# A change to a kernel

A Trainium2 kernel in raw Bass. Each change is traced through the code before it is run; then its result is given, and at the end why.

## The inputs

From the reference program:

~~~python
D_MODEL = 1024
BATCH = 1
SEQ = 256
DEPTH = 2
GRID_W = 64
HEAD_DIM = 128
ATTN_WIDTH = D_MODEL
N_HEADS = ATTN_WIDTH // HEAD_DIM
N_KV_HEADS = 2
GROUP = N_HEADS // N_KV_HEADS
KV_WIDTH = N_KV_HEADS * HEAD_DIM
Q_BLOCK = 128
ROPE_THETA = 10000.0
ROPE_HALF = HEAD_DIM // 2
POOL_WINDOWS = (2, 4, 8, 16)
N_POOL_GROUPS = 4
POOL_WIDTH = D_MODEL // 2
POOL_GROUP_DIM = POOL_WIDTH // N_POOL_GROUPS
IN_COLS = ATTN_WIDTH + 2 * KV_WIDTH + POOL_WIDTH + 2 * D_MODEL
N_PEER_HEADS = 8
PEER_QUERY_DIM = 512
SUBKEY_DIM = PEER_QUERY_DIM // 2
N_KEYS = 128
N_EXPERTS = N_KEYS * N_KEYS
PEER_TOPK = 16
TOKEN_BLOCK = 128
N_ADA = 6
EPS = 1e-6
CTX_LEN = 256
N_HEADS_2 = 16
HEAD_DIM_2 = D_MODEL // N_HEADS_2
D_FF = 2816
N_MIXERS = 2
NA_KH_MAX = 8
NA_KW = 16
NA_QC = 16
NA_KBW = 2 * NA_KW
CONV_W = 3
ROPE_BASE = 10000.0
N_MOD = 9
N_NA_LAYERS = (DEPTH + N_MIXERS - 1) // N_MIXERS
N_CONV_LAYERS = DEPTH // N_MIXERS
DN_ALPHA = (2.0 * DEPTH) ** 0.25
LN_EPS = 1e-6
def setup_inputs(seed=0):
    out = dict(first_inputs(seed))
    for name, value in second_inputs(seed + 1).items():
        if name != "x":
            out[name + "_2"] = value
    return out
def setup_inputs(seed=0):
    import zlib
    import numpy as np
    out = dict(_drawn_inputs(seed))
    spreads = {}
    factors = {'ada_b': 3.935,
     'norm_mix_w': 3.745,
     'q_norm_w': 8.0,
     'k_norm_w': 8.0,
     'pool_scale': 4.09,
     'norm_ffn_w': 2.795,
     'ctx_2': 200.0,
     'ada_b_2': 4.44,
     'na_rpb_2': 64.0,
     'c_ctx_2': 8.0}
    for name, (base, spread) in spreads.items():
        noise = np.random.default_rng([zlib.crc32(name.encode()), seed]).standard_normal(out[name].shape)
        drawn = base * np.exp(spread * noise) if base else spread * noise
        out[name] = jnp.asarray(drawn.astype(out[name].dtype))
    for name, factor in factors.items():
        out[name] = (out[name] * factor).astype(out[name].dtype)
    return out
~~~

## The kernel

This version passes the check below. Parts that the changes do not touch are left out, as marked.

~~~python
from collections import namedtuple
import numpy as np
import concourse.bass as bass
from concourse import mybir
from concourse.alu_op_type import AluOpType as ALU
F32 = mybir.dt.float32
F32R = mybir.dt.float32r
U32 = mybir.dt.uint32
ACT = mybir.ActivationFunctionType
AX = mybir.AxisListType
P = 128
D = 1024
KT = D // P
T = 256
TT = T // P
DEPTH = 2
GRID_W = 64
EPS = 1e-6
HEADS, KV_HEADS, HEAD_DIM = 8, 2, 128
# ... lines 20 to 22 left out
ROW_UNITS = 12
# ... lines 24 to 26 left out
HEADS2, HEAD_DIM2 = 16, 64
# ... lines 28 to 73 left out
def plan():
# ... lines 75 to 102 left out
    add("na_o", KT, True)
# ... lines 104 to 130 left out
    for name, units, split, source, groups in rows:
        before = ROW_UNITS if name.startswith("w_in") else 0
        out[name] = Stage(name, units, split, source, place[name, 0], s, r, g - before)
# ... lines 134 to 146 left out
def operands_made():
# ... lines 148 to 151 left out
    order += [(name, KT) for name in ("ffn.0.0", "ffn.0.0.x", "kv_ctx", "qkv", "na_o", "ffn.0.1", "ffn.1.0", "conv_in",
# ... lines 153 to 158 left out
BOUNDARIES = ("na_o", "ffn.0.1", "ffn.1.0", "conv_o", "ffn.1.1")
NORM_OF = {"na_o": (0, 1), "ffn.0.1": (0, 2), "ffn.1.0": (1, 0), "conv_o": (1, 1), "ffn.1.1": (1, 2)}
def column_places():
    at, out = 0, {}
# ... lines 163 to 166 left out
TABLES = [("ident", P), ("iota", P), ("cos1", T), ("sin1", T), ("inv_count", POOL_GROUPS * T),
          ("cos2", T), ("sin2", T), ("cos2_q", T), ("sin2_q", T), ("swap2", P), ("mask", GRID_W)]
def table_places():
    at, out = 0, {}
# ... lines 171 to 182 left out
        self.at = {}
    def __call__(self, name, k=1):
        self.at[name] = self.at.get(name, 0) + k
        return self.at[name]
def build(nc, ctx, stream, columns, tables, x_in, ctx_in, rpb, c_rows, norm_rows, head_rows, h_spill, c_spill, gate_spill, out):
    stages, order, place, spans, folded_units, fold_at, _ = plan()
    fold_after = folds_after()
    made = operands_made()
# ... lines 191 to 194 left out
    def sem(name):
        return ctx.enter_context(nc.semaphore(name))
    X = sb("X", [P, KT, T])
    XHL = sb("XHL", [P, KT, 2, T], F32R)
    XH, XL = XHL[:, :, 0, :], XHL[:, :, 1, :]
# ... lines 200 to 214 left out
    c_rows_at = side[:, 0:2 * D]
    c_query = side[:, 0:D].rearrange("p (n w) -> p n w", w=D // 2)
# ... lines 217 to 222 left out
    ident = sb("ident", [P, P])
# ... lines 224 to 229 left out
        at = 72 * DEPTH if side else 72 * l
# ... lines 231 to 235 left out
    c_kept = sb("c_kept", [P, 2, D // 2])
    small = sb("small", [P, 64])
    UNREAD = 62
    XT = X[:, :, :].rearrange("p k t -> p (k t)").rearrange("p (n w) -> p n w", w=D)
# ... lines 240 to 243 left out
    def stat(at, n=1):
        return small[:, at:at + n]
    TOTAL, LOCAL, SPREAD, APART, BETWEEN, MEAN, VARIANCE, DEVIATION, INVERSE, OFFSET = (0, 4, 8, 12, 14, 16, 18, 20, 22, 24)
    banks = [ctx.enter_context(nc.psum_tensor(f"bank{i}", [P, 512], F32)) for i in range(8)]
    def A(at, n):
        return arena[:, at:at + n]
    def tiles(at, n, w=T):
# ... lines 251 to 254 left out
        at = col_at[name][0]
# ... lines 256 to 265 left out
    QUERY, SCORES, REPL, CAND, CREPL, EQ, PICK = 0, 8192, 12288, 14336, 16384, 18432, 20480
    VALS, IDXU, IDXF = 22528, 22784, 23040
    TOPV, TOPU, TOPA, TOPB, TMPU = 23296, 23424, 23552, 23680, 24192
    CHOICES = 24320
    CANDIDATES = 4 * TOPK + 4 * (TOPK - 4)
    DECODE, DECODED = 25088, 25088 + 5 * P
    CTX, BIAS, X2, TAB2, RMS2 = 0, 2048, 10240, 14336, 16128
# ... lines 273 to 278 stand in the diff
    GATED, SQUARED = 12288, 14336
    X2HL = in_arena("X2HL", [P, KT, 2, T], X2, F32R)
    first_pair = (XH, XL, XHL[:, :, :, :].rearrange("p k two t -> p k (two t)"))
    second_pair = (X2HL[:, :, 0, :], X2HL[:, :, 1, :], X2HL[:, :, :, :].rearrange("p k two t -> p k (two t)"))
    pool_pair = (in_arena("pool_h", [P, POOL_GROUPS, T], POOLX, F32R)[:, :, :],
                 in_arena("pool_l", [P, POOL_GROUPS, T], POOLX + POOL_GROUPS * T, F32R)[:, :, :])
    merged_pair = (in_arena("merged_h", [P, KT, T], MERGED, F32R)[:, :, :],
# ... lines 286 to 292 left out
    def heads_of(at, tt, keys=False):
        first = at + tt * TOKEN_HEADS
        return A(first + D, KV_HEADS * HEAD_DIM) if keys else A(first, D)
# ... lines 296 to 304 left out
    c_experts = tiles(SUMS + D, 2, D // 2)
    unread_experts, unread_ffn = tiles(SUMS, 2, D // 2), tiles(QT, 2, D // 2)
    token_sums = tiles(SUMS, TT, D)
# ... lines 308 to 313 left out
    def norm_row(n, which, half):
        at = NORM_ROWS[n] + D * which + HALF * half
# ... lines 316 to 342 left out
    xh_ready = sem("xh_ready")
    xl_ready = sem("xl_ready")
# ... lines 345 to 348 left out
    dve_step = sem("dve_step")
# ... lines 350 to 356 left out
    swapped = sem("swapped")
    roped = sem("roped")
    gates_sig = sem("gates_sig")
    scores_ready = sem("scores_ready")
    negmax_ready = sem("negmax_ready")
    exp_done = sem("exp_done")
    probs_ready = sem("probs_ready")
# ... lines 364 to 369 stand in the diff
    sum_turned = sem("sum_turned")
    route_scores = sem("route_scores")
    route_evacuated = sem("route_evacuated")
    top_shifted = sem("top_shifted")
    top_exp = sem("top_exp")
    choices_ready = sem("choices_ready")
# ... lines 376 to 432 left out
    def ctx_tile_at(j, late):
        k, rest = divmod(j - late - CTX_FROM, 3)
# ... lines 435 to 440 left out
    def _(sp):
# ... lines 442 to 454 left out
        sp.dma_start(c_kept[:, :, :], c_rows[0, :, :].rearrange("p (n w) -> p n w", w=D // 2)).then_inc(c_loaded, 16)
# ... lines 456 to 515 left out
    def _(pool):
        pool.dma_start(X[:, :, :], x_in).then_inc(x_loaded, 16)
        pool.dma_start(cols[:, :], columns).then_inc(prepared, 16)
        pool.dma_start(ident[:, :], tables[:, tab_at["ident"][0]:tab_at["ident"][0] + P]).then_inc(prepared, 16)
        pool.dma_start(iota[:, :], tables[:, tab_at["iota"][0]:tab_at["iota"][0] + P]).then_inc(prepared, 16)
        pool.memset(mean_d[:, :], 1.0 / D).then_inc(constants_set, 1)
# ... lines 522 to 525 left out
        for n in range(2):
            pool.dma_start(c_rows_at[:, n * D:(n + 1) * D], c_rows[1 + n, :, :]).then_inc(rows_loaded, 16)
        for l in range(DEPTH):
            if l:
                pool.wait_ge(xl_ready, made["w_in.1"])
                pool.dma_start(c_query, c_spill[0, :, :].rearrange("p (n w) -> p n w", w=D // 2))\
                    .then_inc(query_c_loaded, 16)
                pool.dma_start(c_experts, c_spill[0, :, :].rearrange("p (n w) -> p n w", w=D // 2))\
# ... lines 534 to 538 left out
            if l == 0:
                pool.wait_ge(c_ready, 2)
                for n in range(2):
                    pool.dma_start(c_spill[n, :, :], c_rows_at[:, n * D:(n + 1) * D]).then_inc(c_stored, 16)
                pool.wait_ge(c_stored, 32)
            else:
                pool.wait_ge(folded, folds_by("fold1.1", 47))
                pool.dma_start(c_kept[:, :, :], c_spill[1, :, :].rearrange("p (n w) -> p n w", w=D // 2))\
# ... lines 547 to 553 left out
        for k in range(KT):
            if k >= 2:
                pool.wait_ge(xl_ready, made["ffn.0.0"] - KT + k - 1)
            pool.dma_start(HS[:, k % 2, :], ctx_in[:, k, :]).then_inc(ctx_staged[k % 2], 16)
        pool.wait_ge(xl_ready, made["ffn.0.0"])
        pool.wait_ge(gate_done, KEYS * DEPTH)
        pool.dma_start(c_ffn, c_spill[0, :, :].rearrange("p (n w) -> p n w", w=D // 2)).then_inc(ffn_c_loaded, 16)
# ... lines 561 to 563 left out
        for qb in range(TT):
            for r2 in range(2):
                row = 2 * qb + r2
                dst = arena[64 * r2:64 * r2 + 64, BIAS + qb * HEADS2 * T:BIAS + (qb + 1) * HEADS2 * T]
                pool.dma_start(dst.rearrange("p (h r) -> p h r", h=HEADS2),
# ... lines 569 to 571 left out
        for n, name in enumerate(("ffn.0.0.x", "qkv")):
            pool.wait_ge(xl_ready, made[name])
# ... lines 574 to 580 left out
        def load_gate(n, name=None, units=(0, 0)):
# ... lines 582 to 584 left out
            for part, k in enumerate(units):
# ... lines 586 to 588 left out
                pool.dma_start(A(GATE_SPREAD, D)[:, at], gate_spill[n:n + 1, at].broadcast_to([P, HALF]))\
                    .then_inc(gate_loaded, 16)
        def load_norm(n, name, units):
            for part, k in enumerate(units):
                beside(name, k)
                which, quarter = divmod(part, 4)
                at = slice(T * quarter, T * (quarter + 1))
                pool.dma_start(A(NORM_ROWS[n] + D * which, D)[:, at],
# ... lines 597 to 609 left out
    def _(act):
# ... lines 611 to 613 left out
        def hi(st, k, i=0, per=0):
            s, q = st.s + k, place[st.name, k]
            for half in range(2):
# ... lines 617 to 620 left out
                act.activation(wh[:, n % 4, :], raw[:, q % 4, HALF * half:HALF * (half + 1)],
                               ACT.Copy).then_inc(hi_ready, 1)
# ... lines 623 to 654 left out
        def second_part(at):
            def evacuate(k, bank, released):
                act.activation(arena[:, bass.ds(at + k * T, T)], bank[:, T:2 * T], ACT.Copy).then_inc(parts_copied, 1)
            return evacuate
        def to_arena(at, func=ACT.Copy, scale=1.0):
# ... lines 660 to 663 left out
        def pairs(st, nin, func, hooks=None, then=None, opened=False):
# ... lines 665 to 673 left out
            def second_parts(j):
# ... lines 675 to 679 left out
                act.activation(AG[:, j % 2, :], banks[4 + (st.g + j) % 2][:, T:2 * T], ACT.Copy).then_inc(parts_copied, 1)
                group_done(st, j * per if j else 1)
                act.activation(AP_[:, j % 2, :], banks[6 + (st.g + j) % 2][:, T:2 * T], ACT.Copy).then_inc(parts_copied, 1)
# ... lines 683 to 719 left out
        def operand(ks, source, shift=None, pair=first_pair):
            for k in ks:
                act.wait_ge(m_ready, seen("m_ready"))
                if shift is None:
                    act.activation(pair[0][:, k, :], source[:, k, :], ACT.Copy).then_inc(xh_ready, 1)
                else:
                    act.activation(pair[0][:, k, :], source[:, k, :], ACT.Identity, bias=shift(k)).then_inc(xh_ready, 1)
# ... lines 727 to 734 left out
        def take_table(func):
            act.activation(small[:, UNREAD:UNREAD + 1], eps[:, 0:1], func)
        def token_root(bank, func, dst, updates=0):
# ... lines 738 to 741 left out
        def copy_sum(st):
            for half in range(2):
                sum_closed(act, st, half)
                act.activation(token_sums[:, 0, HALF * half:HALF * (half + 1)], banks[half][:, :],
                               ACT.Copy).then_inc(sum_copied[0], 1)
# ... lines 747 to 753 left out
        for l in range(DEPTH):
# ... lines 755 to 770 left out
            def normed_heads(tt, heads):
                for h in heads:
                    source = banks[6 + tt][:, (h - HEADS) * P:(h - HEADS + 1) * P] if h >= HEADS else \
                        banks[2 * tt + h // 4][:, (h % 4) * P:(h % 4 + 1) * P]
                    act.activation(A(PROJ + tt * TOKEN_HEADS + h * P, P), source, ACT.Copy,
# ... lines 776 to 788 left out
            for tt in range(TT):
                square_heads(tt, banks[6 + tt], D, KV_HEADS * HEAD_DIM)
            for tt in range(TT):
                act.activation(A(VN, 2 * T).rearrange("p (g n w) -> p g n w", g=KV_HEADS, w=P)[:, :, tt, :],
                               banks[6 + tt][:, T:2 * T].rearrange("p (g w) -> p g w", w=P),
                               ACT.Copy).then_inc(first_values, 1)
# ... lines 795 to 809 left out
            for c in range(5):
                act.wait_ge(head_turned, 5 * l + c + 1)
                act.activation(A(ROPED + 512 * c, 512), banks[TURN_BANKS[c]][:, :], ACT.Copy).then_inc(roped, 1)
# ... lines 813 to 819 left out
            def exps(h):
# ... lines 821 to 823 left out
                for qb in range(TT):
                    if hh >= 2:
                        act.wait_ge(transposed, hh - 1)
                    act.activation(A(PR + (h % 2) * 512 + qb * T, T), banks[HEAD_BANKS[h % 4]][:, qb * T:(qb + 1) * T],
                                   ACT.Exp, bias=small[:, o + 2 + qb:o + 3 + qb], scale=softmax_scale,
                                   accum_out=small[:, o + 4 + qb:o + 5 + qb]).then_inc(exp_done, 1)
# ... lines 830 to 835 left out
            for h in range(HEADS):
                hh = l * HEADS + h
                act.wait_ge(transposed, hh + 1)
                if hh >= 2:
                    act.wait_ge(pv_done, hh - 1)
                act.activation(A(PT + (h % 2) * 512, 512), banks[6 + h % 2][:, :], ACT.Copy).then_inc(pt_copied, 1)
                if h + 2 < HEADS:
                    exps(h + 2)
                act.wait_ge(pv_done, hh + 1)
                act.activation(XH[:, h, :], banks[2 + h % 2][:, 0:T], ACT.Copy).then_inc(xh_ready, 1)
# ... lines 846 to 860 left out
            for c in range(4):
                if c == 3:
                    hi(U, 0)
                for tt in range(TT):
# ... lines 865 to 868 left out
                    act.activation(A(SCORES + tt * LISTS * KEYS + c * 512, 512), banks[6 + tt][:, :],
                                   ACT.Copy).then_inc(route_evacuated, 1)
            def row_highs(j, i=0):
# ... lines 872 to 874 left out
                act.activation(AH[:, j % 2, :], AP_[:, j % 2, :], ACT.Copy).then_inc(row_high, 1)
            first = l * BATCHES
            for u in range(KEYS):
# ... lines 878 to 882 left out
                for b in batches_of(u):
                    act.wait_ge(unweighted_ready, first + b + 1)
                    act.wait_ge(onehots_free, first + b + 1)
                    for n in range(BATCH):
                        t = BATCH * b + n
                        last = act.activation(by_weight[:, b % 2, n * P:(n + 1) * P], unweighted[:, n * P:(n + 1) * P],
                                              ACT.Copy, scale=routed[:, 2, t:t + 1])
# ... lines 890 to 894 left out
                for b in batches_of(u - 2):
# ... lines 896 to 898 left out
                    act.activation(A(b * HOT, HOT), banks[b % 2][:, :], ACT.Copy).then_inc(gate_banks_free, 1)
# ... lines 900 to 910 left out
            for j in range(2 + unrolled // 4 * 4, KEYS):
# ... lines 912 to 914 left out
                if k is not None:
                    act.wait_ge(m_ready, seen("m_ready"))
                    act.activation(XH[:, k, :], HS[:, k % 2, :], ACT.Copy).then_inc(xh_ready, 1)
# ... lines 918 to 921 left out
        ctx_tiles, modul, rms = tiles(CTX, KT), tiles(TMP, KT), A(RMS2, T)
# ... lines 923 to 929 left out
        def order_gate(n):
            act.wait_ge(gate_loaded, 32 * (n + 1))
            act.activation(A(GATE_ROW, D).rearrange("p (k w) -> p k w", w=P),
                           A(GATE_SPREAD, D).rearrange("p (w k) -> p k w", k=KT), ACT.Copy).then_inc(gate_ready, 1)
        def token_statistics(n):
# ... lines 935 to 939 left out
            act.activation(stat(DEVIATION, TT), stat(VARIANCE, TT), ACT.Sqrt, bias=eps[:, 0:1],
                           scale=1.0 / D).then_inc(deviation_ready, 1)
        def boundary(n):
            token_statistics(n)
            act.wait_ge(inverse_ready, n + 1)
            part = XT[:, 0, T:D]
            act.activation(part, part, ACT.Identity, bias=stat(OFFSET), scale=stat(INVERSE)).then_inc(normed_first, 1)
            def round_tile(k):
# ... lines 948 to 951 left out
                act.activation(XH[:, k, :], modul[:, k, :], ACT.Copy).then_inc(xh_ready, 1)
# ... lines 953 to 973 left out
        def values(st, tokens):
            group_done(st, st.units - 1)
            for tt in range(TT):
                for half in range(2):
                    act.activation(A(VNAT + (tokens + tt) * D + HALF * half, HALF), banks[2 * tt + half][:, :],
                                   ACT.Copy).then_inc(v_ready, 1)
# ... lines 980 to 997 left out
        product(st, None, 16, 24, then=stages["na_o"])
        values(st, 0)
        before = DEPTH * HEADS
        def exps2(n):
            act.wait_ge(negmax_ready, before + n + 1)
            if n >= 2:
                act.wait_ge(transposed, before + 2 * (n - 2) + 2)
            o = 8 * (n % 4)
            for i in range(2):
                act.activation(A(PR2 + (n % 2) * 1024 + i * 512, 512), banks[PAIR_BANKS[n % 2] + i][:, :], ACT.Exp,
# ... lines 1008 to 1014 stand in the diff
        for n in range(HEADS2):
            for i in range(2):
                act.wait_ge(transposed, before + 2 * n + i + 1)
                if n >= 2:
                    act.wait_ge(pv_done, before + n - 1)
                act.activation(A(PT2 + (n % 2) * 1024 + i * 512, 512), banks[2 + i][:, :],
# ... lines 1021 to 1029 stand in the diff
        product(stages["na_o"], then=stages["ffn.0.1"], both=True)
        boundary(0)
        pairs(stages["ffn.0.1"], 2, ACT.Silu, {18: lambda: order_gate(1)}, then=stages["ffn.1.0"], opened=True)
        take_table(ACT.Sqrt)
        hi(stages["ffn.1.0"], 1)
        boundary(1)
        pairs(stages["ffn.1.0"], 2, ACT.Silu, {18: lambda: order_gate(2)}, then=stages["conv_in"], opened=True)
# ... lines 1037 to 1053 left out
    def _(dve):
        seen = Seen()
        steps = Steps()
        tt_op = dve.tensor_tensor
        MUL, ADD, SUB = ALU.mult, ALU.add, ALU.subtract
# ... lines 1059 to 1062 left out
        def lo(st, k, i=0, per=0):
            s, q = st.s + k, place[st.name, k]
            for half in range(2):
                n = 2 * s + half
                dve.wait_ge(hi_ready, n + 1 + 2 * per * i)
                tt_op(wl[:, n % 4, :], raw[:, q % 4, HALF * half:HALF * (half + 1)], wh[:, n % 4, :].bitcast(F32),
                      SUB).then_inc(lo_ready, 1)
            if (st.name, k) in fold_after:
                fold(st.name, *fold_after[st.name, k])
        def fold(host, name, n):
            q = place[name, n]
            if name == "fold2":
                l, at = divmod(n, 72)
# ... lines 1076 to 1084 left out
            unit = raw[:, q % 4, :].rearrange("p (n w) -> p n w", w=D // 2)
# ... lines 1086 to 1130 left out
        def pairs(st, nin, combine, hooks=None, then=None, opened=False):
# ... lines 1132 to 1148 left out
            def middle(j, i, body):
# ... lines 1150 to 1166 left out
                tt_op(AL[:, j % 2, :], AP_[:, j % 2, :], AH[:, j % 2, :].bitcast(F32), SUB).then_inc(act_ready, 1)
# ... lines 1168 to 1198 left out
        def rest(ks, source, shift=None, pair=first_pair):
            for k in ks:
                dve.wait_ge(xh_ready, seen("xh_ready"))
                high = pair[0][:, k, :].bitcast(F32)
                if shift is None:
                    tt_op(pair[1][:, k, :], source[:, k, :], high, SUB).then_inc(xl_ready, 1)
                else:
                    dve.scalar_tensor_tensor(pair[1][:, k, :], source[:, k, :], shift(k), high, ADD,
                                             SUB).then_inc(xl_ready, 1)
# ... lines 1208 to 1240 left out
        def stream_sum(st, factor, view, semaphore):
            for half in range(2):
                sum_closed(dve, st, half)
                dve.tensor_copy(token_sums[:, 1, HALF * half:HALF * (half + 1)], banks[2 + half][:, :])\
                   .then_inc(sum_copied[1], 1)
            for k in range(KT):
                if k % 2 == 0:
                    dve.wait_ge(sum_turned, seen("sum_turned"))
                dve.scalar_tensor_tensor(view[:, k, :], turned_sum(k), factor(k), view[:, k, :], MUL,
                                         ADD).then_inc(semaphore, 1)
        def rest_of_head(k):
            dve.wait_ge(xh_ready, seen("xh_ready"))
            tt_op(XL[:, k, :], banks[6 + k % 2][:, 0:T], XH[:, k, :].bitcast(F32), SUB).then_inc(xl_ready, 1)
        def modulation(l, base, n, side):
            return second_mod(l, base + 8 * n, base + 8 * (n + 1), side)
        def operand_coefficients(l, base, side, weight, bias=None):
            step(dve.tensor_scalar(coef[:, 0, :], modulation(l, base, 1, side), 1.0, None, ADD))
            settle()
            if bias is not None:
                step(tt_op(coef[:, 1, :], column(bias, 0, KT), coef[:, 0, :], MUL))
                settle()
                step(tt_op(coef[:, 1, :], coef[:, 1, :], modulation(l, base, 0, side), ADD))
# ... lines 1263 to 1270 left out
        for l in range(DEPTH):
# ... lines 1272 to 1402 left out
            tt_op(pm, pm, u, SUB).then_inc(pool_ready, 1)
# ... lines 1404 to 1414 left out
            def maxes(h):
# ... lines 1416 to 1418 left out
                step(dve.reduce_max(small[:, o:o + 2], banks[HEAD_BANKS[h % 4]][:, :].rearrange("p (q k) -> p q k", q=TT), AX.X))
                settle()
                dve.tensor_scalar(small[:, o + 2:o + 4], small[:, o:o + 2], -softmax_scale, None, MUL)\
                   .then_inc(negmax_ready, 1)
            def normalise(h):
                hh = l * HEADS + h
                o = (h % 4) * 8
                dve.wait_ge(exp_done, 2 * (hh + 1))
                step(dve.reciprocal(small[:, o + 6:o + 8], small[:, o + 4:o + 6]))
                settle()
                for qb in range(TT):
                    p = A(PR + (h % 2) * 512 + qb * T, T)
                    dve.tensor_scalar(p, p, small[:, o + 6 + qb:o + 7 + qb], None, MUL).then_inc(probs_ready, 1)
# ... lines 1432 to 1452 left out
            for h in range(HEADS):
# ... lines 1454 to 1457 left out
                dve.wait_ge(xh_ready, seen("xh_ready"))
                tt_op(XL[:, h, :], banks[2 + h % 2][:, 0:T], XH[:, h, :].bitcast(F32), SUB).then_inc(xl_ready, 1)
# ... lines 1460 to 1483 left out
            for tt in range(TT):
# ... lines 1485 to 1544 left out
                tt_op(tiles(RW, PEER_HEADS, TOPK), topv, topv[:, :, 0:1].broadcast_to([P, PEER_HEADS, TOPK]),
                      SUB).then_inc(top_shifted, 1)
# ... lines 1547 to 1585 left out
            for tt in range(TT):
                dve.wait_ge(top_exp, seen("top_exp"))
                w3 = tiles(CHOICES + 384 * tt + 256, PEER_HEADS, TOPK)
                step(dve.reduce_sum(small[:, 0:PEER_HEADS], w3, AX.X))
                settle()
                step(dve.reciprocal(small[:, 8:8 + PEER_HEADS], small[:, 0:PEER_HEADS]))
                settle()
                tt_op(w3, w3, small[:, 8:16].unsqueeze(2).broadcast_to([P, PEER_HEADS, TOPK]),
# ... lines 1594 to 1624 left out
            def row_lows(j, i=0):
# ... lines 1626 to 1628 left out
                tt_op(AL[:, j % 2, :], AP_[:, j % 2, :], AH[:, j % 2, :].bitcast(F32), SUB).then_inc(row_ready, 1)
# ... lines 1630 to 1650 left out
            for j in range(2 + unrolled // 4 * 4, KEYS):
# ... lines 1652 to 1662 left out
                if k is not None:
                    dve.wait_ge(xh_ready, seen("xh_ready"))
                    tt_op(XL[:, k, :], HS[:, k % 2, :], XH[:, k, :].bitcast(F32), SUB).then_inc(xl_ready, 1)
# ... lines 1666 to 1669 left out
        ctx_tiles, modul, rms = tiles(CTX, KT), tiles(TMP, KT), A(RMS2, T)
# ... lines 1671 to 1686 left out
        def centre(view, tile_wise=True):
            dve.wait_ge(stat_ready, seen("stat_ready"))
            for k in range(KT):
                tt_op(view[:, k, :], view[:, k, :], banks[6][:, 0:T], SUB).then_inc(centred, 1)
# ... lines 1691 to 1737 left out
        def masked(n):
            dve.wait_ge(bias_loaded, 16 * TT * 2)
            part = A(BIAS, TT * HEADS2 * T).rearrange("p (n c) -> p n c", c=GRID_W)[:, n * eighth:(n + 1) * eighth, :]
            step(tt_op(part, part, spread(mask, eighth), ADD))
        eighth = TT * HEADS2 * ROWS // 8
# ... lines 1743 to 1765 left out
        def rope2(at, cos, sin, c, n):
            x = tiles(at + 512 * c, 2)
            step(tt_op(tiles(TMP, 2), x, spread(cos, 2), MUL))
# ... lines 1769 to 1773 left out
            tt_op(x, x, tiles(TMP, 2), ADD).then_inc(roped, 1)
# ... lines 1775 to 1779 left out
        for c, (a, b) in enumerate(((18, 20), (20, 21), (21, 23), (23, 24))):
            rope2(KTL, cos2, sin2, c, 4 + c)
            update_view((4 + c,))
            product(st, None, a, b, then=stages["na_o"])
        before = DEPTH * HEADS
        def maxes2(n):
            t, qb = divmod(n, 2)
            o = 8 * (n % 4)
            for i in range(2):
                bank = banks[PAIR_BANKS[n % 2] + i]
                dve.wait_ge(scores_ready, before + 2 * n + i + 1)
                step(tt_op(bank[:, 0:T], bank[:, 0:T], A(BIAS + (qb * HEADS2 + 2 * t + i) * T, T), ADD))
            for i in range(2):
                dve.wait_ge(dve_step, steps.n - 1)
# ... lines 1794 to 1818 stand in the diff
            operand_coefficients(next_l, next_base, 0, f"ln_g.{l}.{which}", f"ln_b.{l}.{which}")
        def lo_half(st, k, half):
            n, q = 2 * (st.s + k) + half, place[st.name, k]
            dve.wait_ge(hi_ready, n + 1)
            tt_op(wl[:, n % 4, :], raw[:, q % 4, HALF * half:HALF * (half + 1)], wh[:, n % 4, :].bitcast(F32),
                  SUB).then_inc(lo_ready, 1)
        def token_sums_closed(st, n):
# ... lines 1826 to 1863 left out
            step(tt_op(stat(APART, TT), stat(LOCAL, TT), stat(LOCAL + TT, TT), SUB))
# ... lines 1865 to 1879 left out
        def boundary(st, n, then):
# ... lines 1881 to 1885 left out
            for tt, a, b in ((0, 0, T), (1, 0, T), (1, T, D)):
# ... lines 1887 to 1923 left out
        def ffn(name, l, which, n, then, after=None):
# ... lines 1925 to 1937 left out
        product(stages["na_o"], None, then=stages["ffn.0.1"])
        boundary(stages["na_o"], 0, stages["ffn.0.1"])
# ... lines 1940 to 2014 left out
    def _(pe):
# ... lines 2016 to 2025 left out
        def tile(st, k, i, per, out, pair):
            awaited = st.name in made and k == 0 and per == 0
            for half in range(2):
                n = 2 * (st.s + k) + half
                pe.wait_ge(lo_ready, n + 1 + 2 * per * i)
                for kk in range(4):
                    kt = 4 * half + kk
                    if awaited:
                        pe.wait_ge(xl_ready, made[st.name] - KT + kt + 1)
                    last = three(out, n, P * kk, P * (kk + 1), pair[0][:, kt, :], pair[1][:, kt, :], kt == 0,
                                 kt == KT - 1)
                last.then_inc(halves_free, 1)
        def merged_passes(out, n, a, b, pair, kt):
            high, both = pair[0][:, kt, :], pair[2][:, kt, :]
            if kt < KT - 1:
                pe.matmul(out, wh[:, n % 4, a:b], both, start=kt == 0, stop=False, skip_group_check=True)
# ... lines 2042 to 2051 left out
        def merged_opening(st, outs, pair):
            for half in range(2):
                pe.wait_ge(lo_ready, 2 * (st.s + 1) + half + 1)
                for kk in range(4):
                    kt = 4 * half + kk
                    pe.wait_ge(xl_ready, made[st.name] - KT + kt + 1)
                    for c in range(2):
                        last = merged_passes(outs[c], 2 * (st.s + c) + half, P * kk, P * (kk + 1), pair, kt)
                        if kk == 3 and (half or c == 0):
                            last.then_inc(halves_free, 1 + (half and c))
        def opening(st, outs, pair, shared):
            for half in range(2):
                pe.wait_ge(lo_ready, 2 * (st.s + 1) + half + 1)
                for kk in range(4):
                    kt = 4 * half + kk
                    pe.wait_ge(xl_ready, made[st.name] - KT + kt + 1)
                    for c in range(2):
                        last = three(outs[c], 2 * (st.s + c) + half, P * kk, P * (kk + 1), pair[0][:, kt, :],
                                     pair[1][:, kt, :], kt == 0 and not (shared and c), kt == KT - 1 and not
# ... lines 2071 to 2073 left out
        def product(st, a=0, b=None, pair=first_pair, opened=False, merged=False):
            b = st.units if b is None else b
            def one(k, i, per):
# ... lines 2077 to 2080 left out
                elif merged:
                    pe.wait_ge(xl_ready, made[st.name])
# ... lines 2083 to 2126 left out
        def query_rows(st):
            for k in range(KT):
                pe.wait_ge(xl_ready, made[st.name] - KT + k + 1)
# ... lines 2130 to 2138 left out
        def key_rows(st):
            for k in range(KT):
                n = 2 * (st.s + KT) + k
                pe.wait_ge(lo_ready, n + 1)
                for tt in range(TT):
# ... lines 2144 to 2146 left out
                    last = pe.matmul(out, XL[:, k, at], wh[:, n % 4, :], start=False, stop=k == KT - 1)
                last.then_inc(halves_free, 1)
        def value_rows(st, a, b, pair):
            for k in range(a, b):
                kt = k - (st.units - KT)
                for half in range(2):
                    n = 2 * (st.s + k) + half
                    pe.wait_ge(lo_ready, n + 1)
                    for tt in range(TT):
                        out, at = banks[2 * tt + half][:, :], slice(tt * P, (tt + 1) * P)
                        high, low = pair[0][:, kt, at], pair[1][:, kt, at]
                        pe.matmul(out, high, wh[:, n % 4, :], start=kt == 0, stop=False)
                        pe.matmul(out, high, wl[:, n % 4, :], start=False, stop=False)
                        last = pe.matmul(out, low, wh[:, n % 4, :], start=False, stop=kt == KT - 1)
# ... lines 2161 to 2208 left out
        def turn_sum():
            for half in range(2):
# ... lines 2211 to 2213 left out
                for o in range(4 * half, 4 * half + 4):
                    for tt in range(TT):
                        last = pe.transpose(turned_sum(o)[:, tt * P:(tt + 1) * P], token_sums[:, tt, o * P:(o + 1) * P],
                                            ident[:, :])
# ... lines 2218 to 2231 left out
        for l in range(DEPTH):
# ... lines 2233 to 2241 left out
            for c in range(5):
                for h in (2 * c, 2 * c + 1):
                    for tt in range(TT):
                        last = pe.transpose(banks[TURN_BANKS[c]][:, (h % 2) * T + tt * P:(h % 2) * T + (tt + 1) * P],
                                            A(ROT + tt * TOKEN_HEADS + h * P, P), ident[:, :])
# ... lines 2247 to 2257 left out
            def scores(h):
                for qb in range(TT):
                    last = pe.matmul(banks[HEAD_BANKS[h % 4]][:, qb * T:(qb + 1) * T], A(ROPED + h * T + qb * P, P),
                                     A(ROPED + (8 + h // 4) * T, T), start=True, stop=True)
                last.then_inc(scores_ready, 1)
            def begin_projection(kt):
                st = stages[f"attn_o.{l}"]
                n = 2 * st.s + kt // 4
                if kt == 0:
                    pe.wait_ge(exp_done, 2 * HEADS * l + 2 * (HEADS - 3))
                    pe.wait_ge(lo_ready, 2 * st.s + 2)
                for k in (kt, kt + 1):
                    pe.wait_ge(xl_ready, made[st.name] - HEADS + k + 1)
                    last = three(banks[4 + st.g % 2][:, 0:T], n, P * (k % 4), P * (k % 4 + 1), first_pair[0][:, k, :],
                                 first_pair[1][:, k, :], k == 0, k == KT - 1)
                if kt % 4 == 2:
                    last.then_inc(halves_free, 1)
            def turn_probs(h):
                hh = l * HEADS + h
                pe.wait_ge(probs_ready, 2 * (hh + 1))
                if h >= 2:
                    pe.wait_ge(pt_copied, hh - 1)
                for qb in range(TT):
                    for kt in range(TT):
                        last = pe.transpose(banks[6 + h % 2][:, kt * T + qb * P:kt * T + (qb + 1) * P],
                                            A(PR + (h % 2) * 512 + qb * T + kt * P, P), ident[:, :])
# ... lines 2284 to 2290 left out
            for k in range(POOL_GROUPS):
                pe.wait_ge(xl_ready, made[st.name] - POOL_GROUPS + k + 1)
# ... lines 2293 to 2296 left out
            for h in range(HEADS):
                hh = l * HEADS + h
                if h + 3 < HEADS:
                    if h:
                        pe.wait_ge(exp_done, 2 * hh)
# ... lines 2302 to 2307 left out
                if h >= 2:
                    pe.wait_ge(xl_ready, made[f"attn_o.{l}"] - HEADS + h - 1)
                else:
                    pe.wait_ge(pool_gated, 4 * l + 3 + h)
                for kt in range(TT):
                    last = pe.matmul(banks[2 + h % 2][:, 0:T], A(VN + (h // 4) * T + kt * P, P),
                                     A(PT + (h % 2) * 512 + kt * T, T), start=kt == 0, stop=kt == TT - 1)
                last.then_inc(pv_done, 1)
# ... lines 2316 to 2349 left out
            for u in range(KEYS):
# ... lines 2351 to 2354 left out
                if u == TURN_AT:
                    for tt in range(TT):
                        pe.wait_ge(choices_ready, seen("choices_ready"))
                        for n in range(3):
                            last = pe.transpose(banks[tt][:, n * P:(n + 1) * P], A(CHOICES + 384 * tt + n * P, P),
                                                ident[:, :])
# ... lines 2361 to 2415 left out
        before = DEPTH * HEADS
        def scores2(n):
            t, qb = divmod(n, 2)
            at = t * T
            for keys, k_at in enumerate((KTL, KTC)):
                for i in range(2):
                    part = slice(64 * i, 64 * i + 64)
                    if n >= 2 and keys == 0:
                        pe.wait_ge(exp_done, 2 * before + 2 * (n - 2) + i + 1)
                    last = pe.matmul(banks[PAIR_BANKS[n % 2] + i][:, keys * T:(keys + 1) * T],
                                     arena[part, QT + at + qb * P:QT + at + (qb + 1) * P],
                                     arena[part, k_at + at:k_at + at + T], start=True, stop=True)
                    if keys:
# ... lines 2429 to 2435 stand in the diff
                    last = pe.transpose(banks[2 + i][:, kt * P:(kt + 1) * P],
                                        A(PR2 + (n % 2) * 1024 + i * 512 + kt * P, P), ident[:, :])
                last.then_inc(transposed, 1)
        def values2(n):
            t, qb = divmod(n, 2)
            if qb == 0 and t >= 2:
# ... lines 2442 to 2453 stand in the diff
        pe.wait_ge(roped, 5 * DEPTH + 8)
        pe.wait_ge(v_ready, 6)
        scores2(1)
        scores2(2)
        pe.wait_ge(v_ready, 8)
        turn_probs2(0)
        for n in range(HEADS2):
            if n + 3 < HEADS2:
                scores2(n + 3)
# ... lines 2463 to 2468 stand in the diff
                for half in range(2):
                    n = 2 * (st.s + k) + half
                    pe.wait_ge(lo_ready, n + 1)
                    for tt in range(TT):
                        out, at = banks[2 * tt + half][:, :], slice(tt * P, (tt + 1) * P)
                        high, low = XH[:, k, at], XL[:, k, at]
# ... lines 2475 to 2480 left out
        def boundary(n):
            pe.wait_ge(local_mean, len(CHUNKS) * n + 1)
            keep_busy(18, banks[4])
            for o in range(KT):
# ... lines 2485 to 2489 left out
                for tt in range(TT):
                    last = pe.transpose(turned_tile(n, o)[:, tt * P:(tt + 1) * P], XT[:, tt, o * P:(o + 1) * P],
                                        ident[:, :])
                if o % 2:
                    last.then_inc(pair_turned, 1)
        projection_rows(stages["na_o"], 0, KT - 1)
        pe.wait_ge(view_ready, 1 + 2 * KT)
        pe.wait_ge(xl_ready, made["na_o"])
        for tt in range(TT):
            for o in range(KT):
                last = pe.transpose(banks[4 + 2 * tt + o // 4][:, (o % 4) * P:(o % 4 + 1) * P],
                                    X[:, o, tt * P:(tt + 1) * P], ident[:, :])
        last.then_inc(base_turned, 1)
        projection_rows(stages["na_o"], KT - 1, KT)
# ... lines 2504 to 2517 left out
def shape_tables():
    at, n = table_places()
# ... lines 2520 to 2523 left out
    put("ident", np.eye(P, dtype=np.float32))
# ... lines 2525 to 2550 left out
    rope("2", HEAD_DIM2, 10000.0 ** (-np.arange(16) / 16))
    for name in ("cos2", "sin2"):
        a, w = at[name]
        put(name + "_q", out[:, a:a + w] * HEAD_DIM2 ** -0.5)
# ... lines 2555 to 2564 left out
def column_units(w):
    return w.reshape(D, -1, P).transpose(1, 2, 0)
def fill_stream(i):
# ... lines 2568 to 2570 left out
        at = stages[name].source
        stream[at:at + len(units)] = units
    for l in range(DEPTH):
        w, k_end = i["w_in"][l], HEADS * HEAD_DIM + 2 * KV_HEADS * HEAD_DIM
        put(f"w_in.{l}", np.concatenate([
            w[:, :D].reshape(KT, P, UNIT),
            w[:, D:k_end].reshape(KT // 2, 2, P, HALF).transpose(0, 2, 1, 3).reshape(KT // 2, P, UNIT),
# ... lines 2578 to 2601 left out
    at = stages["qkv"].source + 2 * KT
    stream[at:at + KT] = i["na_w_qkv_2"][0][:, 2 * D:].reshape(KT, P, UNIT)
    put("na_o", i["na_w_out_2"][0].reshape(KT, P, UNIT))
# ... lines 2605 to 2608 left out
    at, n = column_places()
# ... lines 2610 to 2630 left out
def skewed_bias(rpb):
    pad = GRID_W - NA_KW
    padded = np.zeros((HEADS2, RPB_H, RPB_W + 2 * pad), np.float32)
    padded[:, :, pad:pad + RPB_W] = rpb
    rows = [padded[:, :, GRID_W - 1 - qc:2 * GRID_W - 1 - qc] for qc in range(GRID_W)]
    return np.stack(rows).reshape(GRID_W, HEADS2, RPB_H * GRID_W)
def kernel(**inputs):
# ... lines 2638 to 2641 left out
    arrays = {
        "stream": fill_stream(i), "columns": fill_columns(i), "tables": shape_tables(),
        "x_t": transposed_tokens(i["x"]), "ctx_t": transposed_tokens(i["ctx_2"]), "rpb": skewed_bias(i["na_rpb_2"][0]),
        "c_rows": np.stack([np.tile(i[name].reshape(1, D), (P, 1)) for name in ("c", "c_2", "c_ctx_2")]),
# ... lines 2646 to 2651 left out
    out = nc.dram_tensor("out_t", (P, TT, D), F32, kind="ExternalOutput").ap()
    h_spill = nc.dram_tensor("h_spill", (KEYS, P, T), F32, kind="Internal").ap()
    c_spill = nc.dram_tensor("c_spill", (2, P, D), F32, kind="Internal").ap()
    gate_spill = nc.dram_tensor("gate_spill", (len(BOUNDARIES), D), F32, kind="Internal").ap()
# ... lines 2656 to 2659 left out
    return np.ascontiguousarray(y.transpose(1, 0, 2).reshape(T, D))[None]
~~~

## The check

Each version is built for the chip and then run in the instruction-level simulator with its race detector on. The run must end, and the outputs must be finite and agree with the reference within bounds. A version can fail by a data race, a semaphore race, a deadlock, NaN or inf, wrong values, a read of memory that it has not written, or a refusal by the build. The simulator fills memory that was never written with NaN and refuses most reads of bytes that still belong to an earlier tile.

## Change 1, to the kernel above

~~~diff
--- before.py
+++ after.py
@@ -273,6 +273,7 @@
     QT, KTL, KTC, TMP, VNAT = 16384, 18432, 22528, 26624, 28672
     ZSQ = VNAT
     PR2, PT2 = 10240, 12288
+    HEAD_TOKENS = TMP
     CONV, CU, CT = 16384, 2048, 4352
     GATE_ROW, GATE_SPREAD = 0, 1024
     NORM_ROWS = (22528, 24576, 28672, 30720, 6400)
@@ -364,6 +365,8 @@
     transposed = sem("transposed")
     pt_copied = sem("pt_copied")
     pv_done = sem("pv_done")
+    second_scaled = sem("second_scaled")
+    second_turned = sem("second_turned")
     pool_ready = sem("pool_ready")
     pool_gated = sem("pool_gated")
     sum_copied = [sem(f"sum_copied{i}") for i in range(TT)]
@@ -1008,7 +1011,7 @@
                                bias=small[:, o + 2 + i:o + 3 + i], scale=1.0,
                                accum_out=small[:, o + 4 + i:o + 5 + i]).then_inc(exp_done, 1)
         def head_pair_out(t):
-            act.wait_ge(pv_done, before + 2 * t + 2)
+            act.wait_ge(second_turned, 2 * t + 2)
             act.activation(XH[:, t, :], banks[6 + t % 2][:, 0:T], ACT.Copy).then_inc(xh_ready, 1)
         exps2(0)
         exps2(1)
@@ -1021,9 +1024,9 @@
                                ACT.Copy).then_inc(pt_copied, 1)
             if n + 2 < HEADS2:
                 exps2(n + 2)
-            if n % 2 == 0 and n:
+            if n % 2 and n > 1:
                 head_pair_out(n // 2 - 1)
-            if n == 9:
+            if n == 10:
                 order_gate(0)
         head_pair_out(KT - 1)
         take_table(ACT.Sqrt)
@@ -1794,25 +1797,36 @@
                 step(dve.reduce_max(small[:, o + i:o + i + 1], banks[PAIR_BANKS[n % 2] + i][:, :], AX.X))
             settle()
             dve.tensor_scalar(small[:, o + 2:o + 4], small[:, o:o + 2], -1.0, None, MUL).then_inc(negmax_ready, 1)
-        def normalise2(n):
+        def inverse2(n):
             o = 8 * (n % 4)
             dve.wait_ge(exp_done, 2 * before + 2 * n + 2)
             step(dve.reciprocal(small[:, o + 6:o + 8], small[:, o + 4:o + 6]))
+        def scaled2(n):
+            t, qb = divmod(n, 2)
+            o = 8 * (n % 4)
+            dve.wait_ge(pv_done, before + n + 1)
             settle()
+            if n >= 2:
+                dve.wait_ge(second_turned, n - 1)
             for i in range(2):
-                p = A(PR2 + (n % 2) * 1024 + i * 512, 512)
-                dve.tensor_scalar(p, p, small[:, o + 6 + i:o + 7 + i], None, MUL).then_inc(probs_ready, 1)
+                at = T + qb * P + i * HEAD_DIM2
+                dve.tensor_scalar(A(HEAD_TOKENS + (n % 2) * P + i * HEAD_DIM2, HEAD_DIM2),
+                                  banks[6 + t % 2][:, at:at + HEAD_DIM2], small[:, o + 6 + i:o + 7 + i], None,
+                                  MUL).then_inc(second_scaled, 1)
         maxes2(0)
         maxes2(1)
-        normalise2(0)
+        inverse2(0)
         maxes2(2)
         for n in range(HEADS2):
             if n + 1 < HEADS2:
-                normalise2(n + 1)
+                inverse2(n + 1)
             if n + 3 < HEADS2:
                 maxes2(n + 3)
-            if n % 2 == 0 and n:
+            if n:
+                scaled2(n - 1)
+            if n % 2 and n > 1:
                 rest_of_head(n // 2 - 1)
+        scaled2(HEADS2 - 1)
         rest_of_head(KT - 1)
         add_bias(0, 2, 48, 72)
         def coefficients(l, which, next_l, next_base):
@@ -2429,7 +2443,7 @@
                         last.then_inc(scores_ready, 1)
         def turn_probs2(n):
             for i in range(2):
-                pe.wait_ge(probs_ready, 2 * before + 2 * n + i + 1)
+                pe.wait_ge(exp_done, 2 * before + 2 * n + i + 1)
                 if n:
                     pe.wait_ge(pt_copied, 2 * 8 + 2 * (n - 1) + i + 1)
                 for kt in range(4):
@@ -2442,12 +2456,18 @@
                 pe.wait_ge(xl_ready, made["na_o"] - KT + t - 1)
             for i in range(2):
                 pe.wait_ge(pt_copied, 2 * 8 + 2 * n + i + 1)
-            for kt in range(4):
-                for i in range(2):
-                    last = pe.matmul(banks[6 + t % 2][64 * i:64 * i + 64, qb * P:(qb + 1) * P],
-                                     A(VNAT + kt * D + (2 * t + i) * HEAD_DIM2, HEAD_DIM2),
-                                     A(PT2 + (n % 2) * 1024 + i * 512 + kt * P, P), start=kt == 0, stop=kt == 3)
+            for i in range(2):
+                at = T + qb * P + i * HEAD_DIM2
+                for kt in range(4):
+                    last = pe.matmul(banks[6 + t % 2][:, at:at + HEAD_DIM2],
+                                     A(PT2 + (n % 2) * 1024 + i * 512 + kt * P, P),
+                                     A(VNAT + kt * D + (2 * t + i) * HEAD_DIM2, HEAD_DIM2), start=kt == 0, stop=kt == 3)
             last.then_inc(pv_done, 1)
+        def turn_head(n):
+            t, qb = divmod(n, 2)
+            pe.wait_ge(second_scaled, 2 * n + 2)
+            pe.transpose(banks[6 + t % 2][:, qb * P:(qb + 1) * P], A(HEAD_TOKENS + (n % 2) * P, P),
+                         ident[:, :]).then_inc(second_turned, 1)
         pe.wait_ge(roped, 5 * DEPTH + 5)
         scores2(0)
         value_rows(stages["qkv"], 23, 24, second_pair)
@@ -2463,6 +2483,9 @@
             if n + 1 < HEADS2:
                 turn_probs2(n + 1)
             values2(n)
+            if n:
+                turn_head(n - 1)
+        turn_head(HEADS2 - 1)
         def projection_rows(st, a, b):
             for k in range(a, b):
                 pe.wait_ge(xl_ready, made[st.name] - KT + k + 1)
~~~

### Trace

1. The diff, hunk by hunk.
 - `HEAD_TOKENS = TMP`: arena columns from 26624, two slots of P.
 - New semaphores `second_scaled` and `second_turned`.
 - ACT: `head_pair_out(t)` now waits `second_turned >= 2t+2` and moves to odd n > 1. `order_gate(0)` moves from n = 9 to n = 10.
 - DVE: `normalise2` is split into `inverse2` (reciprocal) and `scaled2`, which reads columns 256..511 of bank 6 or 7 and writes HEAD_TOKENS. `rest_of_head` moves to odd n.
 - PE: `turn_probs2` waits on `exp_done`. `values2` swaps its operands and writes [128, 64] blocks at `T + qb*P + i*64`. `turn_head` transposes into columns `qb*P`.
 - PE loop: `turn_head(n-1)` follows `values2(n)`, with a last `turn_head(15)`.

2. Shapes. PT2 holds keys on partitions and queries on columns. The matmul takes it as lhsT [128 keys, 128 queries] with V [128 keys, 64], so the output is [128 queries, 64]. For i = 1, qb = 1 the columns are 256+128+64 = 448..511, inside the bank. HEAD_TOKENS is [128 queries, 128 dims] in SBUF, and its transpose is [128 dims, 128 queries]. Dims 64i..64i+63 land on the same partitions as before. Scaling per query partition by 1/sum commutes with the sum over keys. Operands are legal and the values agree.

3. Does clearing accumulation bits hurt? Group i = 0 finishes kt 0..3 before group i = 1 starts with `start=kt == 0`. The Trainium skill on PSUM says the first matmul clears bits over the bank and leaves the data. No group is open when another starts, nor when `turn_head` writes, so finished sums survive.

4. Statistics slots. `scaled2(n-1)` runs after `maxes2(n+3)`, and (n+3)%4 equals (n-1)%4. With n = 1, `maxes2(4)` writes small[0:4] and `scaled2(0)` reads small[6:8]. `exps2(4)` writes small[4:6], which `inverse2(0)` has already read. The next reciprocal in that slot is `inverse2(4)`, in iteration 3, after `scaled2(0)` in iteration 1. The reciprocal's visibility is covered by `settle()` in `scaled2`. The slots hold.

5. HEAD_TOKENS bytes. `scaled2(n)` writes slot n%2 after `second_turned >= n-1`, which means turns 0..n-2 are complete; that frees the slot. `turn_head(n)` waits `second_scaled >= 2n+2`, so both halves are written. TMP's printed earlier user is DVE `rope2`; in the printed lines `modul` is touched only in the boundary, after the heads. The `NORM_ROWS` region at 24576 holds 2·1024 columns and ends at 26624, exactly where this begins. No byte overlap is printed.

6. Moved waits. `turn_probs2(n)` now reads raw exponentials after their own `exp_done`. Nothing later increments `probs_ready` in this part, and its reader here is gone too. PR2 reuse is still guarded by `transposed`, the sole reader now being the transpose.

7. Could the new chain deadlock? Take n = 3..4.
 - `values2(4)` needs XL of head 0. That comes from `rest_of_head(0)` in DVE iteration 3, after `inverse2(4)`, `maxes2(6)` and `scaled2(2)`.
 - `scores2(6)` is issued at the head of PE iteration 3. `scaled2(2)` needs `values2(2)` from iteration 2 and turn 0.
 - `head_pair_out(0)` in ACT iteration 3 needs `second_turned` 2, from `turn_head(1)` in PE iteration 2. That waits for `scaled2(1)`, which sits in DVE iteration 2 behind `maxes2(5)`; `scores2(5)` opens PE iteration 2.
 - At the end, `scaled2(15)` follows `values2(15)`, `turn_head(15)` follows it, then `head_pair_out(7)` and `rest_of_head(7)`.
 The chain advances at each point.

8. Banks 6 and 7 across engines. ACT reads bank 6+t%2 after both turns of pair t. For t = 0, PE's next writes go to bank 7, and `values2(4)` waits on XL. That reader is closed by the kept `xl_ready` wait.

9. Is the new DVE reader of that bank ordered with PE's writes? Take pair t = 0. `values2(0)` writes bank 6 and reaches `pv_done` before+1. `scaled2(0)` then reads bank 6, columns 256..383, on all partitions. `values2(1)` writes bank 6, columns 384..511, also on all partitions. Its waits are `pt_copied` for n = 1 only. Before it, PE issues `scores2(4)`, which waits `exp_done` of item 2, and `turn_probs2(2)`, which waits `exp_done` of item 2 and `pt_copied` of item 1. `turn_head(0)`, the one instruction that waits on `second_scaled` 2, comes after `values2(1)`.

10. Does ACT supply the order indirectly? `exps2(2)` waits `negmax_ready` from `maxes2(2)`, issued before the DVE loop. The PT copy for item 1 waits `transposed` and, for n ≥ 2 only, `pv_done`. `scaled2(0)` comes after `maxes2(4)` in DVE iteration 1, so its first carrier through `negmax_ready` would be `maxes2(5)`. Nothing before `values2(1)` depends on that. No edge exists.

11. Middle trip, t = 3. `scaled2(6)` reads bank 7 after `pv_done` before+7. `values2(7)` follows `turn_head(5)`, which proves only `scaled2(5)`. The same gap appears. DVE does `maxes2(10)` first, which needs `scores2(10)` at the start of the very PE iteration that holds `values2(7)`, so overlap in time is plausible rather than remote.

12. A second pair of accesses: `turn_head(2t)` writes columns 0..127 of the bank while `scaled2(2t+1)` reads columns 384..511. The latter waits `second_turned >= 2t`, which covers turns up to 2t-1, not 2t. For t = 0 there is no `second_turned` wait at all, because n = 1. These are unordered too. The last pair, t = 7, has the same form.

13. Are disjoint columns enough? The Trainium skill on PSUM says a TensorE write with a VectorE read in one bank and one 32-partition quadrant collides even at disjoint columns. All four quadrants are shared here. The old `values2` had no reader between the two qb writes, so this exposure is new.

14. Weighing. Arithmetic, slot reuse, bits and progress all hold. The remaining fault is the unordered use of banks 6 and 7: `values2(2t+1)` against `scaled2(2t)`, met first at t = 0, then `turn_head(2t)` against `scaled2(2t+1)`. The bytes differ, so the values would stay right if only bytes were tracked. The forecast is a race report for a PSUM bank conflict.

Verdict before the run: it fails with a data race (chance of passing: 17 in 100).

### Result

The version failed with a data race.

~~~text
PsumBankConflict: PSUM bank conflict (core 0): DVE READ(bank6) and the earlier PE WRITE(bank6) both use PSUM bank 6, partitions 0-31, and nothing orders them: the earlier instruction is PE instruction #16942 and engine DVE is only synchronized with PE instructions through #16926.
Prior Instruction I-34147 :  PE Matmult out=[dt.float32@bank6_set+448:[[512, 128], [1, 64]]] in=[dt.float32@arena_set+31808:[[32768, 128], [1, 64]], dt.float32@arena_set+14208:[[32768, 128], [1, 128]]] start_tensor_calc=False stop_tensor_calc=True tile_size=(128, 128) tile_position=(0, 0)  update:S[pv_done]++1
Current Instruction I-17726 : DVE TensorScalarPtr wait:S[dve_step]>=859 out=[dt.float32@arena_set+26624:[[32768, 128], [1, 64]]] in=[dt.float32@bank6_set+256:[[512, 128], [1, 64]], dt.float32@small_set+6:[[64, 128], [1, 1]]] op0=AluOpType.mult reverse0=False op1=AluOpType.bypass reverse1=False apply_transpose=False is_tensor_scalar_addr=False is_scalar_tensor_tensor=False is_tensor_tensor_scan=False negate_second_output=False  update:S[second_scaled]++1
~~~

## Trying a fix

Steps 9 to 13 found it. PE #16942 is `values2(1)`, column 448 of bank 6, with `pv_done`; DVE I-17726 is `scaled2(0)` at column 256, ordered only through #16926. `values2(n)` must await `scaled2(n-1)`; step 12's `scaled2(n)` must await `turn_head(n-1)`.

~~~diff
--- before.py
+++ after.py
@@ -1807,6 +1807,6 @@
             dve.wait_ge(pv_done, before + n + 1)
             settle()
-            if n >= 2:
-                dve.wait_ge(second_turned, n - 1)
+            if n:
+                dve.wait_ge(second_turned, n)
             for i in range(2):
                 at = T + qb * P + i * HEAD_DIM2
@@ -2455,4 +2455,6 @@
             if qb == 0 and t >= 2:
                 pe.wait_ge(xl_ready, made["na_o"] - KT + t - 1)
+            if n:
+                pe.wait_ge(second_scaled, 2 * n)
             for i in range(2):
                 pe.wait_ge(pt_copied, 2 * 8 + 2 * n + i + 1)
~~~

Each bank now alternates: `values2(2t)`, `scaled2(2t)`, `values2(2t+1)`, `turn_head(2t)`, `scaled2(2t+1)`, `turn_head(2t+1)`, then ACT, then `rest_of_head(t)`. The new risk is a cycle, but `scaled2(n-1)` needs only `scores2(n+3)`, item n+1's exponentials, `values2(n-1)` and `turn_head(n-2)`, all ahead of `values2(n)`; `turn_head(n-1)` needs `scaled2(n-1)` alone. A hidden fault in left-out lines, such as another user of TMP, remains possible but less likely. Chance of passing: 85 in 100.

The patched version passed the check.

The run confirms that the patched version passes the check; it was not run on a chip. The fault is cured with more order than needed. Both "must await" claims in the cause are too wide: for even `n` both waits join accesses to different banks. For odd `n` up to 11, `maxes2(n+4)` already carries `turn_head(n-1)`. The forecast's "needs only" also omits earlier `rest_of_head` calls in the DVE queue. Neither hunk was run alone. For even `n` the patch also gives up a safe overlap of `values2(n)` with `scaled2(n-1)`; for odd `n` that overlap was the fault.

## Why change 1 failed

Before the change both qb blocks of a bank were written before any reader, and the `qb == 0 and t >= 2` wait on `xl_ready` guarded the bank's reuse. The deciding rule, from the message and the Trainium skill on PSUM, is that two engines may not use one bank and quadrant unordered, even at disjoint columns. The skill measured that overlap raising an error, with mostly wrong reads.

On a chip, a run would be harmed when the two overlap (not run).

The trace in hindsight. The forecast was right, and steps 9 and 10 decided it, down to the reported pair. Step 12 is false in part: "For t = 0 there is no `second_turned` wait at all" is true, but "These are unordered too" is not. `scaled2(2t+1)` follows `maxes2(2t+5)`, whose `scores2(2t+5)` PE issues after `turn_head(2t)`, and the skill has PE matmuls complete in program order. That covers t = 0 to 5; only t = 6 and 7 have no such `maxes2`. Step 14 repeats the claim without that limit. The patched version orders this second pair for every t. Step 5 rests partly on left-out lines for users of TMP. The failing run settles only the first pair, and no run tested the second alone.

To carry over. When a change puts one engine's access to a PSUM bank between two accesses by another engine, check that it is ordered with both wherever they share a 32-partition quadrant, even at disjoint columns. Before calling a later pair unordered, check whether another wait on the reader's queue already covers it.
